# A change to a kernel

A Trainium2 kernel in Tile. Each change is traced through the code before it is run; then its result is given, and at the end why.

## The inputs

From the reference program:

~~~python
D_MODEL = 1024
BATCH = 1
SEQ = 256
DEPTH = 2
N_EVEN = (DEPTH + 1) // 2
N_ODD = DEPTH // 2
D_FF = 2816
RMS_EPS = 1e-6
MIX_WIDTH = D_MODEL
GMLP_WIDTH = MIX_WIDTH // 2
GMLP_GROUPS = 4
GMLP_GROUP_DIM = GMLP_WIDTH // GMLP_GROUPS
GMLP_CHUNK = 128
MOBA_WIDTH = MIX_WIDTH - GMLP_WIDTH
MOBA_HEAD_DIM = 128
MOBA_HEADS = MOBA_WIDTH // MOBA_HEAD_DIM
MOBA_BLOCK = 256
MOBA_TOPK = 3
MOBA_Q_CHUNK = 64
ROPE_THETA = 500000.0
ROT_DIM = MOBA_HEAD_DIM // 4
HYB_IN_WIDTH = 2 * GMLP_WIDTH + 3 * MOBA_WIDTH
CONV_WIDTH = 3
CONV_DIM = D_MODEL
NEG_INF = -1e30
kernel_name = 'hybrid_gmlp_moba_shortconv_macaron'
_drawn_inputs = setup_inputs
def setup_inputs(seed: int = 0) -> dict:
    key = jax.random.key(seed)
    ks = jax.random.split(key, 16)
    def nrm(k, shape, fan_in):
        return jax.random.normal(k, shape, jnp.float32) * (fan_in ** -0.5)
    def gain(k, shape):
        return 1.0 + 0.02 * jax.random.normal(k, shape, jnp.float32)
    return {
        'x': jax.random.normal(ks[0], (BATCH, SEQ, D_MODEL), jnp.float32),
        'positions': jnp.broadcast_to(jnp.arange(SEQ, dtype=jnp.int32)[None, :], (BATCH, SEQ)),
        'ffn_norm': gain(ks[1], (DEPTH, 2, D_MODEL)),
        'ffn_w_gate': nrm(ks[2], (DEPTH, 2, D_MODEL, D_FF), D_MODEL),
        'ffn_w_up': nrm(ks[3], (DEPTH, 2, D_MODEL, D_FF), D_MODEL),
        'ffn_w_down': nrm(ks[4], (DEPTH, 2, D_FF, D_MODEL), D_FF),
        'mix_norm': gain(ks[5], (DEPTH, D_MODEL)),
        'hyb_w_in': nrm(ks[6], (N_EVEN, D_MODEL, HYB_IN_WIDTH), D_MODEL),
        'gmlp_v_norm': gain(ks[7], (N_EVEN, GMLP_WIDTH)),
        'gmlp_w_s': nrm(ks[8], (N_EVEN, GMLP_GROUPS, GMLP_CHUNK, GMLP_CHUNK), GMLP_CHUNK),
        'gmlp_b_s': 1.0 + 0.1 * jax.random.normal(ks[9], (N_EVEN, GMLP_GROUPS, GMLP_CHUNK), jnp.float32),
        'hyb_w_out': nrm(ks[10], (N_EVEN, MIX_WIDTH, D_MODEL), MIX_WIDTH),
        'conv_w_in': nrm(ks[11], (N_ODD, D_MODEL, 3 * CONV_DIM), D_MODEL),
        'conv_w': nrm(ks[12], (N_ODD, CONV_WIDTH, CONV_DIM), CONV_WIDTH),
        'conv_w_out': nrm(ks[13], (N_ODD, CONV_DIM, D_MODEL), CONV_DIM),
        'final_norm': gain(ks[14], (D_MODEL,)),
    }
def setup_inputs(seed=0):
    import zlib
    import numpy as np
    out = dict(_drawn_inputs(seed))
    spreads = {}
    factors = {'ffn_norm': 2.903, 'gmlp_v_norm': 24.603, 'final_norm': 8.257, 'gmlp_b_s': 3.157}
    for name, (base, spread) in spreads.items():
        noise = np.random.default_rng([zlib.crc32(name.encode()), seed]).standard_normal(out[name].shape)
        drawn = base * np.exp(spread * noise) if base else spread * noise
        out[name] = jnp.asarray(drawn.astype(out[name].dtype))
    for name, factor in factors.items():
        out[name] = (out[name] * factor).astype(out[name].dtype)
    return out
~~~

## The kernel

This version passes the check below. Parts that the changes do not touch are left out, as marked.

~~~python
import math
from contextlib import ExitStack
import numpy as np
import concourse.bass as bass
import concourse.tile as tile
from concourse import mybir
from concourse._compat import with_exitstack
F32 = mybir.dt.float32
FR = mybir.dt.float32r
I32 = mybir.dt.int32
AF = mybir.ActivationFunctionType
ALU = mybir.AluOpType
AX = mybir.AxisListType
PSUM = bass.MemoryType.PSUM
P = 128
S = 256
NT = S // P
D = 1024
KB = D // P
FF = 2816
FB = FF // P
EPS = 1e-6
H = 4
# ... lines 24 to 74 stand in the diff
    def next(self, later=False):
        i = self.used
        self.used += 1
        if not later:
            self.catch_up()
        parts = self.parts.pop(i)
        return parts["whi"], parts["wlo"]
@with_exitstack
def block_kernel(ctx: ExitStack, tc: tile.TileContext, a, out):
    nc = tc.nc
    const = ctx.enter_context(tc.tile_pool(name="const", bufs=1))
    wpool = ctx.enter_context(tc.tile_pool(name="w", bufs=1))
# ... lines 87 to 136 stand in the diff
                            pattern=[[-1, P]], channel_multiplier=1)
    ones = const.tile([P, P], F32, name="ones")
    nc.vector.memset(ones, 1.0)
    causal = const.tile([P, NT * P], F32, name="causal")
# ... lines 141 to 143 left out
    warm = const.tile([P, 1], F32, name="warm")
    gains = {}
    def gain_rows(dma, sources):
        rows = act.tile([P, P], F32, tag="rows", bufs=2, name="rows")
        nc.vector.memset(rows, 0.0)
        r0 = 0
        for _, v in sources:
# ... lines 151 to 157 stand in the diff
            c = 0
            for name, v in sources:
                gains[name] = g[:, c:c + v.shape[0]]
                c += v.shape[0]
        return columns
    def gain(name, i):
        return gains[name][:, i:i + 1]
    def mm_t(dst, w, x, start, stop):
# ... lines 166 to 171 stand in the diff
        nc.tensor.matmul(dst[:, :S], whi, x[:, S:], start=False, stop=False, skip_group_check=True)
        nc.tensor.matmul(dst[:, :S], wlo, x[:, :S], start=False, stop=stop, skip_group_check=True)
    def mm_n(dst, x, w, start, stop):
        (whi, wlo), (xhi, xlo) = w, x
        nc.tensor.matmul(dst, xhi, whi, start=start, stop=False, skip_group_check=True)
        nc.tensor.matmul(dst, xhi, wlo, start=False, stop=False, skip_group_check=True)
        nc.tensor.matmul(dst, xlo, whi, start=False, stop=stop, skip_group_check=True)
    def rsqrt(dst, src, scale, bias=EPS):
        n = src.shape[-1]
        def tmp(name, dtype=F32):
            return act.tile([P, n], dtype, tag=f"rs_{name}{n}", bufs=1, name=f"rs_{name}")
        v, h, q, z = tmp("v"), tmp("h", I32), tmp("q"), tmp("z")
        nc.vector.tensor_scalar(v, src, scale, bias, op0=ALU.mult, op1=ALU.add)
        nc.vector.tensor_scalar(h, v.bitcast(I32), 1, None, op0=ALU.logical_shift_right)
        nc.vector.tensor_scalar(h, h, -1.0, float(0x5F1FFFF9), op0=ALU.mult, op1=ALU.add)
        y = h.bitcast(F32)
        k = 0.375
        nc.vector.scalar_tensor_tensor(q, y, -0.703952253 * k, y, op0=ALU.mult, op1=ALU.mult)
        nc.vector.tensor_tensor(q, q, v, op=ALU.mult)
        nc.vector.scalar_tensor_tensor(z, q, 0.703952253 * 2.38924456 * k, y, op0=ALU.add, op1=ALU.mult)
        nc.vector.scalar_tensor_tensor(q, z, 1.0 / (k * k), z, op0=ALU.mult, op1=ALU.mult)
        nc.vector.tensor_tensor(q, q, v, op=ALU.mult)
        nc.vector.scalar_tensor_tensor(q, q, -10.0 / 3.0, q, op0=ALU.add, op1=ALU.mult)
        nc.vector.scalar_tensor_tensor(dst, q, 5.0, z, op0=ALU.add, op1=ALU.mult)
    def rsqrt_root(dst, src, scale, bias):
        v, q, y = (act.tile([P, 1], F32, tag=f"rr_{name}", bufs=1, name=f"rr_{name}") for name in "vqy")
        nc.scalar.activation(y, src, AF.Sqrt, scale=scale, bias=bias)
        nc.vector.tensor_scalar(v, src, scale, bias, op0=ALU.mult, op1=ALU.add)
# ... lines 200 to 202 left out
        nc.vector.scalar_tensor_tensor(dst, q, 1.5, y, op0=ALU.add, op1=ALU.mult)
    def half(t, b):
        return t[:, b * S:(b + 1) * S]
    xT = [const.tile([P, 2 * S], F32, name=f"xT{c}") for c in range(KB // 2)]
    class Norm:
        def __init__(self, gain_of):
            self.gain_of = gain_of
            self.x = [None] * KB
            self.acc = act.tile([P, 2 * S], F32, tag="acc", bufs=1, name="acc")
            self.sums = self.rstd = self.rbc = None
        def parts(self, c, src):
# ... lines 214 to 217 left out
            for b in range(2):
                d = 2 * c + b
                hi, lo = half(self.x[d], 0), half(self.x[d], 1)
                nc.vector.scalar_tensor_tensor(lo, half(src, b), self.gain_of(d), hi.bitcast(F32),
                                               op0=ALU.mult, op1=ALU.subtract)
        def squares(self, c):
            if c == 0:
                nc.scalar.activation(self.acc, xT[c], AF.Square)
            else:
                sq = act.tile([P, 2 * S], F32, tag="sq", bufs=2, name="sq")
                nc.scalar.activation(sq, xT[c], AF.Square)
                nc.vector.tensor_tensor(self.acc, self.acc, sq, op=ALU.add)
            if c == KB // 2 - 1:
                self.sums = act.tile([P, S], F32, tag="sums", bufs=1, name="sums")
                nc.vector.tensor_tensor(self.sums, half(self.acc, 0), half(self.acc, 1), op=ALU.add)
        def column(self):
            m = misc()
            for t in range(NT):
                nc.tensor.matmul(m[:, t:t + 1], self.sums[:, t * P:(t + 1) * P], ones[:, :1], start=True, stop=True)
# ... lines 237 to 250 stand in the diff
            norm.parts(c, xT[c])
    def pair(t):
        return t.rearrange("p (b s) -> p b s", b=2)
    def big(name, dtype=F32):
        return act.tile([P, 2, 512], dtype, tag="h", bufs=11, name=name)
    def split(src, j, late=False):
        x = big(f"hx{j}", FR)
        hi, lo = x[:, :, :S], x[:, :, S:]
        nc.scalar.activation(hi, pair(src), AF.Copy)
        def low():
            nc.vector.tensor_tensor(lo, pair(src), hi.bitcast(F32), op=ALU.subtract)
        if late:
            W.afterwards(low)
        else:
            low()
        return [x[:, b] for b in range(2)]
    def copied(p, tag):
        r = act.tile([P, 2 * S], F32, tag=tag, bufs=2, name=tag)
        nc.scalar.activation(pair(r), p, AF.Copy)
        return r
    def added(p, tag):
        r = copied(p[:, :, S:], tag)
        nc.vector.tensor_tensor(pair(r), pair(r), p[:, :, :S], op=ALU.add)
        return r
    def by_token(x, row, tag):
        r = x if len(x.shape) == 2 else act.tile([P, 2 * S], F32, tag=tag, bufs=2, name=tag)
        nc.vector.tensor_tensor(pair(r), pair(x) if len(x.shape) == 2 else x, row.to_broadcast([P, 2, S]),
                                op=ALU.mult)
        return r
    def wcol(w, k, c):
        return w[0][:, k, c * P:(c + 1) * P], w[1][:, k, c * P:(c + 1) * P]
    def t_step(tiles, k, x, start, stop, mm=mm_t):
        for w, p in tiles:
            for b in range(2):
# ... lines 285 to 356 stand in the diff
    small = {}
    def load_small():
        small["turn"] = gain_rows(nc.sync, [
            ("mix", a["mix_norm"].rearrange("l (b p) -> (l b) p", p=P)),
            ("vn", a["gmlp_v_norm"].rearrange("l (b p) -> (l b) p", p=P)),
            ("cw", a["conv_w"].rearrange("l i (b p) -> (l i b) p", p=P))])
        pos = small["pos"] = const.tile([P, NT], I32, name="pos_i")
        nc.sync.dma_start(pos, a["positions"][0].rearrange("(t p) -> p t", p=P))
# ... lines 365 to 373 stand in the diff
                                pattern=[[0, H], [-1, P]], channel_multiplier=1)
    def v3(x):
        return x.rearrange("p (t i) -> p t i", t=NT)
    def angles():
        n = NT * HALF
        def tmp(name):
            return const.tile([P, n], F32, name=name)
        posf = const.tile([P, NT, 1], F32, name="posf")
        nc.vector.tensor_copy(posf[:, :, 0], small["pos"])
        ang, k, kh, kl = tmp("ang"), tmp("ang_k"), tmp("ang_kh"), tmp("ang_kl")
        nc.vector.tensor_tensor(v3(ang), posf.to_broadcast([P, NT, HALF]),
                                small["invf"][:, None, :].to_broadcast([P, NT, HALF]), op=ALU.mult)
# ... lines 386 to 403 left out
    def sines():
        ang, ng = small["ang"]
        sn, cs = (const.tile([P, NT * HALF], F32, name=name) for name in ("sin1", "cos1"))
        nc.scalar.activation(sn, ang, AF.Sin)
        nc.scalar.activation(cs, ng, AF.Sin)
        small["sc"] = sn, cs
    def tables():
        sn, cs = small["sc"]
        cc = const.tile([P, NT, 1, 2, HALF], F32, name="cos2")
        ss = const.tile([P, NT, 1, 2, HALF], F32, name="sin2")
        for j in range(2):
            nc.vector.tensor_copy(cc[:, :, 0, j], v3(cs))
        nc.vector.tensor_scalar(ss[:, :, 0, 0], v3(sn), -1.0, None, op0=ALU.mult)
        nc.vector.tensor_copy(ss[:, :, 0, 1], v3(sn))
# ... lines 418 to 427 stand in the diff
    xin = act.tile([P, NT, D], F32, tag="xn", bufs=1, name="xin")
    x_src = a["x"][0].rearrange("(t p) d -> p t d", p=P)
    def load_x(c):
        nc.sync.dma_start(xin[:, :, c * S:(c + 1) * S], x_src[:, :, c * S:(c + 1) * S])
    load_x(0)
    for c in range(KB // 2):
        W.load_piece(0, 2 * c, 2 * c + 2)
# ... lines 435 to 441 stand in the diff
    turn()
    norm = Norm(lambda d: gain("ffn", d))
    turned = []
    def turn_x(c, p):
        for b in range(2):
            for t in range(NT):
                nc.tensor.transpose(p[:, b * S + t * P:b * S + (t + 1) * P],
                                    xin[:, t, (2 * c + b) * P:(2 * c + b + 1) * P], ident)
        turned.append(p)
    def prepare(c):
        s, e = 2 * c, 2 * c + 2
        W.high(0, s, e)
        W.low(0, s, e)
        norm.parts(c, turned[c])
        W.high(1, s, e)
        W.low(1, s, e)
    for c in range(2):
        turn_x(c, misc())
# ... lines 460 to 466 stand in the diff
                turn_x(c, p[:, c - 2])
            for c in range(2, KB // 2):
                prepare(c)
    for _ in opened:
# ... lines 471 to 489 stand in the diff
        for c in range(2):
            w = W.next()
            for kk in range(4):
                k = 4 * c + kk
                for t in range(NT):
                    mm_n(p[:, t], tuple(half(norm.x[k], j)[:, t * P:(t + 1) * P] for j in range(2)),
                         (w[0][:, kk], w[1][:, kk]), k == 0, k == KB - 1)
            if c == 0 and mid is not None:
                mid()
        return p
    def scaled(p, name, func=AF.Copy):
        r = big(name)
# ... lines 502 to 504 left out
    def rotary(xs):
        cc, ss = small["rot"]
        for t, x in enumerate(xs):
# ... lines 508 to 510 left out
            tb = act.tile([P, H, 2, HALF], F32, tag="rot_b", bufs=2, name="rot_b")
            nc.vector.tensor_tensor(ta, rot, cc[:, t].to_broadcast([P, H, 2, HALF]), op=ALU.mult)
            for j in range(2):
                nc.vector.tensor_tensor(tb[:, :, j], rot[:, :, 1 - j], ss[:, t, :, j].to_broadcast([P, H, HALF]),
                                        op=ALU.mult)
            nc.vector.tensor_tensor(rot, ta, tb, op=ALU.add)
    def heads_t(xs, name):
        r, p = big(name), ps()
        for t, x in enumerate(xs):
            for h in range(H):
                nc.tensor.transpose(p[:, t, h * P:(h + 1) * P], x[:, h * P:(h + 1) * P], ident)
        for t in range(NT):
            nc.scalar.activation(r[:, t], p[:, t], AF.Copy)
# ... lines 524 to 535 stand in the diff
        state["qt"] = heads_t(state["q"], "qT")
    vg_ps = project(take_k)
    q_t, k_t = state["qt"], heads_t(state["k"], "kT")
    vg = scaled(vg_ps, "vg", AF.Gelu_apprx_tanh)
    ssq = act.tile([P, NT], F32, tag="ssq", name="ssq")
    for t in range(NT):
        junk = act.tile([P, 512], F32, tag="ev_g", bufs=2, name="junk")
# ... lines 543 to 545 left out
    def scores():
        s0p, s1p = misc(), ps()
# ... lines 548 to 556 left out
        for pr, sp, t, n in ((pr0[:, 0], s0p, 0, 4), (pr1[:, 0], s1p[:, 0], 1, 2), (pr1[:, 1], s1p[:, 1], 1, 2)):
# ... lines 558 to 565 left out
            for h in range(n):
                nc.scalar.activation(pr[:, h], pr[:, h], AF.Exp, bias=mx[:, h:h + 1], scale=sc,
                                     accum_out=sm[:, h:h + 1])
            groups.append((t, n, pr, sm))
        r2 = act.tile([P, NT], F32, tag="vrstd", name="vrstd")
        rsqrt(r2, ssq, 1.0 / 512)
        for t in range(NT):
            nc.vector.tensor_scalar(vg[t], vg[t], r2[:, t:t + 1], None, op0=ALU.mult)
    def normalize():
        for t, n, pr, sm in groups:
# ... lines 576 to 589 stand in the diff
    v_sb = scaled(v_ps, "v")
    pt_ab, pt_c = big("pt_ab"), big("pt_c")
    pt_a = [pt_ab[:, c].rearrange("p (h k) -> p h k", h=2) for c in range(2)]
    pt_b = pt_c[:, 0].rearrange("p (h k) -> p h k", h=H)
    p = misc()
    for h in range(H):
        nc.tensor.transpose(p[:, h * P:(h + 1) * P], groups[0][2][:, h], ident)
    for c in range(2):
        nc.vector.tensor_copy(pt_a[c][:, :, :P], p[:, c * S:(c + 1) * S].rearrange("p (h k) -> p h k", h=2))
    p = ps()
# ... lines 600 to 608 left out
    def mix():
# ... lines 610 to 616 left out
                    nc.tensor.matmul(p[:, o:o + P], vg[n][:, g * P:(g + 1) * P], small["wt"][:, g],
                                     start=True, stop=True)
        for c in range(2):
            p, m = m_ps[:, c], ms[:, c]
            for b in range(2):
                g = 2 * c + b
                nc.vector.scalar_tensor_tensor(
                    half(m, b).rearrange("p (n t) -> p n t", n=NT), half(p, b).rearrange("p (n t) -> p n t", n=NT),
                    gain("vn", g), small["b"][:, g:g + 1].to_broadcast([P, NT, P]), op0=ALU.mult, op1=ALU.add)
            mixed.append(m)
    heads = []
    def attend():
        o_ps = [misc(), misc()]
        for c in range(2):
            p = o_ps[c]
            for b in range(2):
                h = 2 * c + b
                hs = slice(h * P, (h + 1) * P)
                nc.tensor.matmul(half(p, b), v_sb[0][:, hs], pt_a[c][:, b], start=True, stop=False)
# ... lines 636 to 642 stand in the diff
    nxt = Norm(lambda d: gain("ffn", KB + d))
    out_projection(cat, nxt, (0, 1, 4, 5, 6, 7, 2, 3))
    norm = nxt
    nxt = Norm(lambda d: gain("ffn", 2 * KB + d))
    ffn(norm, nxt)
    norm = nxt
    nxt = Norm(lambda d: gain("mix", KB + d))
    ffn(norm, nxt)
    norm = nxt
    conv = []
    def convolve(c, cp, xp, r2):
        z = act.tile([P, 2, S + 2], F32, tag="z", bufs=2, name="z")
# ... lines 655 to 660 left out
        for i in (1, 0):
            for b in range(2):
                d = 2 * c + b
                nc.vector.scalar_tensor_tensor(half(y, b), z[:, b, i:i + S], gain("cw", i * KB + d), half(y, b),
                                               op0=ALU.mult, op1=ALU.add)
        nc.vector.tensor_tensor(pair(y), pair(y), norm.rbc2, op=ALU.mult)
        return y
    def conv_pair():
        return t_pair(norm.x, mm=mm_s)[:, :, :S]
    first = []
    for p, tag in zip(open_pairs(norm.x, mm=mm_s), ("ev_g", "ev_u")):
        first.append(copied(p[:, :, :S], tag))
    W.catch_up()
# ... lines 674 to 679 stand in the diff
    for c in range(KB // 2):
        if c == 0:
            cn = copied(conv_pair(), "ev_g")
            W.flush()
            y = convolve(c, cp, xp, r2bc)
        nc.vector.tensor_tensor(pair(y), bp, pair(y), op=ALU.mult)
        conv += split(y, f"v{c}")
        if c < KB // 2 - 1:
            cp, xp = cn if c == 0 else conv_pair(), conv_pair()
            y = convolve(c + 1, cp, xp, r2bc)
            bp = conv_pair()
# ... lines 691 to 698 stand in the diff
    def back():
        for c in range(2):
            p2 = ps()
            for t in range(NT):
                p = p2[:, t]
                for j in range(4):
                    src = xT[2 * c + j // 2][:, (j % 2) * S + t * P:(j % 2) * S + (t + 1) * P]
                    nc.tensor.transpose(p[:, j * P:(j + 1) * P], src, ident)
# ... lines 707 to 713 stand in the diff
            mm_n(y, tuple(half(h[f], j)[:, ts_] for j in range(2)), (w[0][:, f - f0, lo:hi], w[1][:, f - f0, lo:hi]),
                 f == 0, f == FB - 1)
    def finish(y, t, lo, hi, part):
        o = xn[:, t, lo:hi]
        nc.vector.scalar_tensor_tensor(o, y, 0.5, o, op0=ALU.mult, op1=ALU.add)
        junk = act.tile([P, 512], F32, tag="ev_g", bufs=2, name="junk")
        nc.scalar.activation(junk[:, :hi - lo], o, AF.Square, accum_out=part)
    def gained(t, lo, hi):
        nc.vector.tensor_tensor(xn[:, t, lo:hi], xn[:, t, lo:hi], g_bc[:, lo:hi], op=ALU.mult)
    sums = [act.tile([P, 4], F32, tag="ssq_f", bufs=2, name=f"ssq_f{t}") for t in range(NT)]
    base = [act.tile([P, 1], F32, tag="base", bufs=2, name=f"base{t}") for t in range(NT)]
    rf = [act.tile([P, 1], F32, tag="rfin", bufs=2, name=f"rfin{t}") for t in range(NT)]
    blocks = [range(f, min(f + 4, FB)) for f in range(0, FB, 4)]
    p0, p1 = ps(), ps()
    y0 = [p0[:, t] for t in range(NT)]
# ... lines 729 to 737 stand in the diff
                finish(y0[t], t, 0, 512, sums[t][:, 0:1])
                nc.vector.tensor_scalar(base[t], sums[t][:, 0:1], 1.0 / D, EPS, op0=ALU.mult, op1=ALU.add)
                gained(t, 0, 512)
# ... lines 741 to 747 stand in the diff
            for fs, w in last:
                down(y, w, fs[0], fs, t, lo - 512, hi - 512)
            finish(y, t, lo, hi, sums[t][:, 1 + j:2 + j])
            if hi < D:
                nc.vector.scalar_tensor_tensor(base[t], sums[t][:, 1 + j:2 + j], 1.0 / D, base[t],
                                               op0=ALU.mult, op1=ALU.add)
                gained(t, lo, hi)
            else:
                rsqrt_root(rf[t], sums[t][:, 1 + j:2 + j], 1.0 / D, base[t])
                o = act.tile([P, 512], F32, tag="sq", bufs=2, name="out_a")
                nc.scalar.activation(o, xn[:, t, :512], AF.Copy, scale=rf[t])
                nc.sync.dma_start(out[0, t * P:(t + 1) * P, :512], o)
                o = act.tile([P, 512], F32, tag="ev_u", bufs=2, name="out_b")
# ... lines 761 to 783 left out
~~~

## The check

Each version is built for the chip and then run in the instruction-level simulator with its race detector on. The run must end, and the outputs must be finite and agree with the reference within bounds. A version can fail by a data race, a semaphore race, a deadlock, NaN or inf, wrong values, a read of memory that it has not written, or a refusal by the build. The simulator fills memory that was never written with NaN and refuses most reads of bytes that still belong to an earlier tile. Tile gives a tile its slot at its first write; tiles of one tag take their slots in the order in which the code first writes them, while other ready work may be reordered; a deadlock over slots is found when the kernel is built.

## Change 1, to the kernel above

~~~diff
--- before.py
+++ after.py
@@ -24,51 +24,69 @@
 HD = 128
 HALF = 16
 NEG = -1e30
-RAW_BUFS = 3
-W_BUFS = 4
-AHEAD = W_BUFS - 1
+RAW_BUFS = 5
+HI_BUFS = 4
+LO_BUFS = 3
+AHEAD = 3
+ORDER = "nnsnsnsnssnsnssnsnssnsnssn"
+class Item:
+    def __init__(self, loads, split, sums=(), drop=None):
+        self.loads, self.sums, self.split = loads, sums, split
+        self.drop = [split] if drop is None else drop
 class Weights:
-    def __init__(self, nc, pool, sources):
-        self.nc, self.pool, self.src = nc, pool, sources
+    def __init__(self, nc, pool, items):
+        self.nc, self.pool, self.items = nc, pool, items
+        self.src = [load for item in items for load in item.loads]
+        self.shapes = {name: tuple(src.shape) for name, src in self.src if src is not None}
         self.loaded = self.highs = self.lows = self.used = 0
         self.raw, self.parts, self.queue = {}, {}, []
+        self.free = [f"raw{i}" for i in range(RAW_BUFS)]
     def load_piece(self, i, s, e):
-        src = self.src[i]
-        _, a, b = src.shape
-        if i not in self.raw:
-            self.raw[i] = self.pool.tile([P, a, b], F32, tag="raw", bufs=RAW_BUFS, name=f"raw{i}")
+        name, src = self.src[i]
+        if name not in self.raw:
+            tag = self.free.pop(0)
+            shape = list(src.shape) if src is not None else [P, 4, 512]
+            self.raw[name] = self.pool.tile(shape, F32, tag=tag, bufs=1, name="raw"), tag
             self.loaded = i + 1
-        self.nc.sync.dma_start(self.raw[i][:, s:e], src[:, s:e])
+        if src is not None:
+            self.nc.sync.dma_start(self.raw[name][0][:, s:e], src[:, s:e])
     def load(self):
-        while self.loaded < min(len(self.src), self.lows + RAW_BUFS):
-            i = self.loaded
-            self.load_piece(i, 0, self.src[i].shape[1])
+        while self.loaded < len(self.src) and self.free:
+            src = self.src[self.loaded][1]
+            self.load_piece(self.loaded, 0, 0 if src is None else src.shape[1])
+    def tile(self, i):
+        return self.raw[self.items[i].split][0]
     def part(self, i, tag):
-        _, a, b = self.src[i].shape
         parts = self.parts.setdefault(i, {})
         if tag not in parts:
-            parts[tag] = self.pool.tile([P, a, b], FR, tag=tag, bufs=W_BUFS, name=f"{tag}{i}")
+            parts[tag] = self.pool.tile(list(self.tile(i).shape), FR, tag=tag,
+                                        bufs=HI_BUFS if tag == "whi" else LO_BUFS, name=f"{tag}{i}")
         return parts[tag]
+    def sum(self, i):
+        for dst, x, y, op in self.items[i].sums:
+            self.nc.vector.tensor_tensor(self.raw[dst][0], self.raw[x][0], self.raw[y][0], op=op)
     def high(self, i, s, e):
-        self.nc.scalar.activation(self.part(i, "whi")[:, s:e], self.raw[i][:, s:e], AF.Copy)
+        self.nc.scalar.activation(self.part(i, "whi")[:, s:e], self.tile(i)[:, s:e], AF.Copy)
         self.highs = i + 1
     def low(self, i, s, e):
-        hi, lo = self.part(i, "whi"), self.part(i, "wlo")
-        self.nc.vector.tensor_tensor(lo[:, s:e], self.raw[i][:, s:e], hi[:, s:e].bitcast(F32), op=ALU.subtract)
+        hi, lo, raw = self.part(i, "whi"), self.part(i, "wlo"), self.tile(i)
+        self.nc.vector.tensor_tensor(lo[:, s:e], raw[:, s:e], hi[:, s:e].bitcast(F32), op=ALU.subtract)
         self.lows = i + 1
-        if e == self.src[i].shape[1]:
-            del self.raw[i]
+        if e == raw.shape[1]:
+            for name in self.items[i].drop:
+                self.free.append(self.raw.pop(name)[1])
             self.load()
     def afterwards(self, fn):
         self.queue.append(fn)
     def catch_up(self):
-        n = min(len(self.src), self.used + AHEAD)
+        n = min(len(self.items), self.used + AHEAD)
         while self.highs < n:
-            self.high(self.highs, 0, self.src[self.highs].shape[1])
-        self.flush(min(len(self.src), self.used + AHEAD - 1))
+            self.sum(self.highs)
+            self.high(self.highs, 0, self.tile(self.highs).shape[1])
+        self.flush(min(len(self.items), self.used + AHEAD - 1))
     def flush(self, n=None):
         while self.lows < (self.highs if n is None else n):
-            self.low(self.lows, 0, self.src[self.lows].shape[1])
+            self.low(self.lows, 0, self.tile(self.lows).shape[1])
         queue, self.queue = self.queue, []
         for fn in queue:
             fn()
@@ -87,50 +105,78 @@
     act = ctx.enter_context(tc.tile_pool(name="act", bufs=1))
     psum = ctx.enter_context(tc.tile_pool(name="psum", bufs=1, space=PSUM))
     ctx.enter_context(tc.manual_schedule())
-    def ps():
-        return psum.tile([P, 2, 512], F32, tag="ps", bufs=3, name="ps")
-    def misc():
-        return psum.tile([P, 512], F32, tag="misc", bufs=2, name="misc")
+    turns = {"ps": 0, "m": 0}
+    def ps(i=None):
+        if i is None:
+            i = turns["ps"] = (turns["ps"] + 1) % 3
+        return psum.tile([P, 2, 512], F32, tag=f"ps{i}", bufs=1, name="ps")
+    def misc(i=None):
+        if i is None:
+            i = turns["m"] = (turns["m"] + 1) % 2
+        return psum.tile([P, 512], F32, tag=f"m{i}", bufs=1, name="misc")
     def cols(w):
         return w.rearrange("(kb p) c -> p kb c", p=P)
-    def ffn_sources(l, s, natural):
+    names = iter(range(1 << 20))
+    def chunk(src):
+        name = next(names)
+        return Item([(name, src)], name)
+    def plain_unit(g, u, c):
+        for w in (g, u):
+            for k in range(0, KB, 4):
+                yield chunk(w[:, k:k + 4, c])
+    def sum_unit(g, u, c):
+        b11, b12, b21, b22, t = (next(names) for _ in range(5))
+        lo, hi = slice(0, 4), slice(4, 8)
+        yield Item([(b11, g[:, lo, c])], b11, drop=[])
+        yield Item([(b12, u[:, lo, c]), (t, None)], t, [(t, b11, b12, ALU.subtract)])
+        yield Item([(b22, u[:, hi, c])], b11, [(b12, b12, b22, ALU.add), (b11, b11, b12, ALU.subtract)], drop=[])
+        yield Item([], b22)
+        yield Item([], b12)
+        yield Item([(b21, g[:, hi, c])], b21, drop=[])
+        yield Item([], b11, [(b11, b11, b21, ALU.add)], drop=[b11, b21])
+    def unit_cols(j):
+        return slice(256 + j * 512, 256 + (j + 1) * 512)
+    def ffn_items(l, s, natural):
         g, u, d = (cols(a[n][l, s]) for n in ("ffn_w_gate", "ffn_w_up", "ffn_w_down"))
-        for p in range(FB // 2):
-            yield g[:, :, p * 256:(p + 1) * 256]
-            yield u[:, :, p * 256:(p + 1) * 256]
+        yield chunk(g[:, :, :256])
+        yield chunk(u[:, :, :256])
+        plain = (i for j in (0, 2, 4) for i in plain_unit(g, u, unit_cols(j)))
+        sums = (i for j in (1, 3) for i in sum_unit(g, u, unit_cols(j)))
+        for c in ORDER:
+            yield next(plain if c == "n" else sums)
         if natural:
             for c in range(2):
                 for f in range(0, FB, 4):
-                    yield d[:, f:min(f + 4, FB), c * 512:(c + 1) * 512]
+                    yield chunk(d[:, f:min(f + 4, FB), c * 512:(c + 1) * 512])
         else:
             for dp in range(KB // 2):
                 for f in range(0, FB, 8):
-                    yield d[:, f:min(f + 8, FB), dp * 256:(dp + 1) * 256]
-    def all_sources():
-        yield from ffn_sources(0, 0, False)
+                    yield chunk(d[:, f:min(f + 8, FB), dp * 256:(dp + 1) * 256])
+    def all_items():
+        yield from ffn_items(0, 0, False)
         w = cols(a["hyb_w_in"][0])
         u = 0
         for c in (2, 3, 1, None, 4, None):
             if c is None:
-                yield w[:, :, u * 256:(u + 1) * 256]
+                yield chunk(w[:, :, u * 256:(u + 1) * 256])
                 u += 1
             else:
                 for k in range(0, KB, 4):
-                    yield w[:, k:k + 4, c * 512:(c + 1) * 512]
+                    yield chunk(w[:, k:k + 4, c * 512:(c + 1) * 512])
         w = cols(a["hyb_w_out"][0])
         for c in range(4):
-            yield w[:, :, c * 256:(c + 1) * 256]
-        yield from ffn_sources(0, 1, False)
-        yield from ffn_sources(1, 0, False)
+            yield chunk(w[:, :, c * 256:(c + 1) * 256])
+        yield from ffn_items(0, 1, False)
+        yield from ffn_items(1, 0, False)
         w = cols(a["conv_w_in"][0])
         for c in range(4):
             for part in (1, 2, 0):
-                yield w[:, :, part * 1024 + c * 256:part * 1024 + (c + 1) * 256]
+                yield chunk(w[:, :, part * 1024 + c * 256:part * 1024 + (c + 1) * 256])
         w = cols(a["conv_w_out"][0])
         for c in range(4):
-            yield w[:, :, c * 256:(c + 1) * 256]
-        yield from ffn_sources(1, 1, True)
-    W = Weights(nc, wpool, list(all_sources()))
+            yield chunk(w[:, :, c * 256:(c + 1) * 256])
+        yield from ffn_items(1, 1, True)
+    W = Weights(nc, wpool, list(all_items()))
     ident = const.tile([P, P], F32, name="ident")
     nc.gpsimd.memset(ident, 0.0)
     nc.gpsimd.affine_select(out=ident, in_=ident, compare_op=ALU.not_equal, fill=1.0, base=0,
@@ -151,7 +197,7 @@
             dma.dma_start(rows[r0:r0 + v.shape[0]], v)
             r0 += v.shape[0]
         def columns():
-            m = misc()
+            m = misc(1)
             nc.tensor.transpose(m[:, :P], rows, ident)
             g = const.tile([P, r0], F32, name=f"gains_{sources[0][0]}")
             nc.vector.tensor_copy(g, m[:, :r0])
@@ -166,6 +212,14 @@
         whi, wlo = w
         nc.tensor.matmul(dst, whi, x, start=start, stop=False, skip_group_check=True)
         nc.tensor.matmul(dst[:, :S], wlo, x[:, :S], start=False, stop=stop, skip_group_check=True)
+    def mm_run(dst, ws, xs, start, stop):
+        n = len(xs)
+        for k in range(0, n, 2):
+            for i in (k, k + 1):
+                nc.tensor.matmul(dst, ws[i][0], xs[i], start=start and i == 0, stop=False, skip_group_check=True)
+            for i in (k, k + 1):
+                nc.tensor.matmul(dst[:, :S], ws[i][1], xs[i][:, :S], start=False, stop=stop and i == n - 1,
+                                 skip_group_check=True)
     def mm_s(dst, w, x, start, stop):
         whi, wlo = w
         nc.tensor.matmul(dst[:, :S], whi, x[:, :S], start=start, stop=False, skip_group_check=True)
@@ -237,14 +291,17 @@
             self.rstd = act.tile([P, NT], F32, tag="rstd", bufs=1, name="rstd")
             rsqrt(self.rstd, m[:, :NT], 1.0 / D)
         def broadcast(self):
+            diag = act.tile([P, NT, P], F32, tag="diag", bufs=1, name="diag")
+            for t in range(NT):
+                nc.vector.tensor_scalar(diag[:, t], ident, self.rstd[:, t:t + 1], None, op0=ALU.mult)
             m = misc()
-            nc.tensor.matmul(m[:, :S], ones, self.sums, start=True, stop=True)
+            nc.tensor.matmul(m[:, :S], ones, diag.rearrange("p t i -> p (t i)"), start=True, stop=True)
             self.rbc = act.tile([P, 1, S], F32, tag="rbc", bufs=1, name="rbc")
-            rsqrt(self.rbc[:, 0], m[:, :S], 1.0 / D)
+            nc.scalar.activation(self.rbc[:, 0], m[:, :S], AF.Copy)
             self.rbc2 = self.rbc.to_broadcast([P, 2, S])
-    def residual(norm, y, scale, halves=2):
+    def residual(norm, y, scale):
         for c in y:
-            for b in range(halves):
+            for b in range(2):
                 nc.vector.scalar_tensor_tensor(pair(xT[c]), y[c][:, :, b * S:(b + 1) * S], scale, pair(xT[c]),
                                                op0=ALU.mult, op1=ALU.add)
         for c in y:
@@ -285,72 +342,161 @@
                 mm(p[:, b], wcol(w, k, b), x, start, stop)
     def open_pairs(xs, order=range(KB), mm=mm_t):
         tiles = [(W.next(later=i > 0), ps()) for i in range(2)]
-        W.flush()
+        W.flush(W.used + 1)
         order = list(order)
         for k in order:
             t_step(tiles, k, xs[k], k == order[0], k == order[-1], mm)
         return [p for _, p in tiles]
-    def t_pair(xs, mid=None, mm=mm_t):
+    def t_pair(xs, mid=None, mm=None):
         w, p = W.next(), ps()
         for b in range(2):
             if b and mid is not None:
                 mid()
+            if mm is None:
+                mm_run(p[:, b], [wcol(w, k, b) for k in range(len(xs))], xs, True, True)
+                continue
             for k in range(len(xs)):
                 mm(p[:, b], wcol(w, k, b), xs[k], k == 0, k == len(xs) - 1)
         return p
     def out_projection(h, norm, order):
-        ys = open_pairs(h, order, mm_s)
+        ys = open_pairs(h, order)
         W.catch_up()
-        residual(norm, dict(enumerate(ys)), 1.0, 1)
+        residual(norm, dict(enumerate(ys)), 1.0)
         done = range(2)
         for c in range(2, KB // 2):
-            y = t_pair(h, mm=mm_s)
+            y = t_pair(h)
             for d in done:
                 norm.squares(d)
-            residual(norm, {c: y}, 1.0, 1)
+            residual(norm, {c: y}, 1.0)
             done = [c]
         norm.squares(c)
+    def sums_of(norm):
+        xg = [big(f"xg{k}") for k in range(2)]
+        for d in range(KB):
+            nc.scalar.activation(xg[d // 4].rearrange("p a (b s) -> p (a b) s", b=2)[:, d % 4],
+                                 half(xT[d // 2], d % 2), AF.Copy, scale=norm.gain_of(d))
+        def x(t, k):
+            return xg[k].rearrange("p a (b s) -> p (a b) s", b=2)[:, :, t * P:(t + 1) * P]
+        tmp = [big(f"xs{i}") for i in range(2)]
+        f = [tmp[i // 2][:, i % 2].rearrange("p (b i) -> p b i", b=4) for i in range(4)]
+        nc.vector.tensor_tensor(f[0], x(1, 1), x(1, 0), op=ALU.subtract)
+        nc.vector.scalar_tensor_tensor(f[1], f[0], -1.0, x(0, 0), op0=ALU.mult, op1=ALU.subtract)
+        nc.vector.tensor_tensor(f[2], x(0, 1), f[1], op=ALU.add)
+        nc.vector.tensor_tensor(f[3], x(1, 0), x(0, 0), op=ALU.subtract)
+        parts = []
+        for i in range(4):
+            r = big(f"xp{i}", FR)
+            src = tmp[i // 2][:, i % 2]
+            nc.scalar.activation(r[:, 0], src, AF.Copy)
+            nc.vector.tensor_tensor(r[:, 1], src, r[:, 0].bitcast(F32), op=ALU.subtract)
+            parts.append([[r[:, j, k * P:(k + 1) * P] for j in range(2)] for k in range(4)])
+        return parts
+    room = {}
     def ffn(norm, nxt, hooks=None, opened=None):
-        h = []
+        h = [None] * FB
+        later = []
         def gated(g, u):
             s, v = (by_token(x, norm.rbc, tag) for x, tag in ((g, "ev_g"), (u, "ev_u")))
             nc.scalar.activation(s, s, AF.Silu)
             nc.vector.tensor_tensor(v, s, v, op=ALU.mult)
-            h.extend(split(v, len(h), True))
-        def block_pair(p, tag):
-            if not opened or p > 3:
-                return added(t_pair(norm.x), tag)
-            y = t_pair(norm.x, mm=mm_s)[:, :, :S]
-            return copied(y, tag) if p == 1 else y
-        if opened:
-            g0, u0 = (copied(p[:, :, :S], tag) for p, tag in zip(opened, ("ev_g", "ev_u")))
-        else:
-            g0, u0 = (added(p, tag) for p, tag in zip(open_pairs(norm.x), ("ev_g", "ev_u")))
+            h[:2] = split(v, 0, True)
+        def turned(v, f):
+            def turn(q):
+                m = misc(1)
+                for b in range(2):
+                    for t in range(NT):
+                        o = (2 * q + b) * P
+                        nc.tensor.transpose(m[:, b * S + t * P:b * S + (t + 1) * P], v[t][:, o:o + P], ident)
+                h[f + 2 * q:f + 2 * q + 2] = split(m, f + 2 * q)
+            later.extend([lambda: None, lambda: turn(0), lambda: turn(1)])
+        def x_at(t, d):
+            return tuple(half(norm.x[d], j)[:, t * P:(t + 1) * P] for j in range(2))
+        def times(u, t, dst, src):
+            nc.vector.scalar_tensor_tensor(dst, u, norm.rstd[:, t:t + 1], src, op0=ALU.mult, op1=ALU.mult)
+        def silu(dst, g, t):
+            nc.scalar.activation(dst, g, AF.Silu, scale=norm.rstd[:, t:t + 1])
+        def plain(f):
+            s = []
+            for j in range(2):
+                p = ps(1 + j)
+                for i in range(2):
+                    w = W.next()
+                    for kk in range(4):
+                        for t in range(NT):
+                            mm_n(p[:, t], x_at(t, 4 * i + kk), (w[0][:, kk], w[1][:, kk]), i + kk == 0, i + kk == 4)
+                    if i and j == 0:
+                        for t in range(NT):
+                            s.append(act.tile([P, 512], F32, tag="ev_g", bufs=2, name="s"))
+                            silu(s[t], p[:, t], t)
+                    if i and j == 1:
+                        v = [act.tile([P, 512], F32, tag="ev_u", bufs=2, name="v") for t in range(NT)]
+                        for t in range(NT):
+                            times(p[:, t], t, v[t], s[t])
+                        turned(v, f)
+                    yield
+        def summed(f, xs):
+            p, b = ps(0), misc(0)
+            a, c = p[:, 0], p[:, 1]
+            if "sums" not in room:
+                room["sums"] = act.tile([P, 4, 512], F32, tag="xn", bufs=1, name="r")
+            p1, q15, q16, s0 = (room["sums"][:, i] for i in range(4))
+            def product(dst, x, first, last):
+                w = W.next()
+                for kk in range(4):
+                    mm_n(dst, x(kk), (w[0][:, kk], w[1][:, kk]), first and kk == 0, last and kk == 3)
+            def add(dst, x, y):
+                nc.vector.tensor_tensor(dst, x, y, op=ALU.add)
+            product(a, lambda k: x_at(0, k), True, True)
+            nc.scalar.activation(p1, a, AF.Copy)
+            yield
+            product(c, lambda k: xs[0][k], True, True)
+            add(q15, p1, c)
+            yield
+            product(b, lambda k: xs[1][k], True, True)
+            add(q16, p1, b)
+            yield
+            product(c, lambda k: xs[2][k], False, True)
+            add(q16, q16, c)
+            yield
+            product(b, lambda k: xs[3][k], False, True)
+            add(q15, q15, b)
+            yield
+            product(a, lambda k: x_at(0, 4 + k), False, True)
+            silu(s0, a, 0)
+            times(q16, 0, q16, s0)
+            yield
+            product(b, lambda k: x_at(1, 4 + k), False, True)
+            add(p1, p1, b)
+            silu(p1, p1, 1)
+            times(q15, 1, q15, p1)
+            turned([q16, q15], f)
+            yield
+        ps_pairs = opened or open_pairs(norm.x)
+        xs = sums_of(norm)
+        g0, u0 = (added(p, tag) for p, tag in zip(ps_pairs, ("ev_g", "ev_u")))
         W.catch_up()
-        for p in range(1, FB // 2):
-            g = block_pair(p, "ev_g")
-            if p == 1:
-                if opened:
-                    W.flush()
-                norm.broadcast()
-                if not opened:
-                    gated(g0, u0)
-            u = block_pair(p, "ev_u")
-            if p == 1 and opened:
-                W.flush()
-                gated(g0, u0)
-            gated(g, u)
-            if hooks and p in hooks:
-                hooks[p]()
+        norm.column()
+        norm.broadcast()
+        gated(g0, u0)
+        steps = {"n": (i for j in (0, 2, 4) for i in plain(2 + 4 * j)),
+                 "s": (i for j in (1, 3) for i in summed(2 + 4 * j, xs))}
+        for i, kind in enumerate(ORDER):
+            next(steps[kind])
+            if later:
+                later.pop(0)()
+            if hooks and i in hooks:
+                hooks[i]()
         if nxt is None:
-            return h
+            return h, later
         for c in range(KB // 2):
             y = ps()
             for f0 in range(0, FB, 8):
                 w = W.next()
                 for b in range(2):
-                    for f in range(f0, min(f0 + 8, FB)):
-                        mm_t(y[:, b], wcol(w, f - f0, b), h[f], f == 0, f == FB - 1)
+                    if later:
+                        later.pop(0)()
+                    n = min(8, FB - f0)
+                    mm_run(y[:, b], [wcol(w, i, b) for i in range(n)], h[f0:f0 + n], f0 == 0, f0 + n == FB)
             residual(nxt, {c: y}, 0.5)
             nxt.squares(c)
         return None
@@ -365,9 +511,9 @@
         invf = small["invf"] = const.tile([P, HALF], F32, name="invf")
         nc.sync.dma_start(invf, bass.AP(tensor=a["inv_freq"].tensor, offset=a["inv_freq"].offset,
                                         ap=[[0, P], [1, HALF]]))
-        w_s = small["w"] = const.tile([P, H, P], F32, name="w_s")
+        w_s = small["w"] = act.tile([P, H, P], F32, tag="sq", bufs=2, name="w_s")
         nc.sync.dma_start(w_s, a["gmlp_w_s"][0].rearrange("g t s -> t g s"))
-        b_bc = small["b"] = const.tile([P, H, P], F32, name="b_bc")
+        b_bc = small["b"] = act.tile([P, H, P], F32, tag="z", bufs=2, name="b_bc")
         nc.sync.dma_start(b_bc, bass.AP(tensor=a["gmlp_b_s"].tensor, offset=a["gmlp_b_s"].offset,
                                         ap=[[0, P], [P, H], [1, P]]))
         nc.gpsimd.affine_select(out=w_s, in_=w_s, compare_op=ALU.is_ge, fill=0.0, base=0,
@@ -418,10 +564,10 @@
         small["rot"] = cc, ss
     def turn_small():
         small["turn"]()
-        wp = misc()
+        wp = misc(1)
         for g in range(H):
             nc.tensor.transpose(wp[:, g * P:(g + 1) * P], small["w"][:, g], ident)
-        w_t = small["wt"] = const.tile([P, H, P], F32, name="w_t")
+        w_t = small["wt"] = act.tile([P, H, P], F32, tag="z", bufs=2, name="w_t")
         nc.scalar.activation(w_t.rearrange("p g t -> p (g t)"), wp, AF.Copy)
     turn = gain_rows(nc.scalar, [("ffn", a["ffn_norm"].rearrange("l s (b p) -> (l s b) p", p=P))])
     nc.scalar.activation(warm, ones[:, :1], AF.Silu)
@@ -435,7 +581,7 @@
         for j in ((1,), (2, 3), (), ())[c]:
             load_x(j)
         W.load_piece(1, 2 * c, 2 * c + 2)
-    W.load_piece(2, 0, KB)
+    W.load_piece(2, 0, 4)
     m = misc()
     for _ in range(6):
         nc.tensor.matmul(m[:, :P], ones, ones, start=True, stop=True)
@@ -460,7 +606,7 @@
         prepare(c)
     opened = [(tuple(W.part(i, tag) for tag in ("whi", "wlo")), ps()) for i in range(2)]
     for k in range(KB):
-        t_step(opened, k, norm.x[k], k == 0, k == KB - 1, mm_s)
+        t_step(opened, k, norm.x[k], k == 0, k == KB - 1)
         if k == 1:
             p = ps()
             for c in range(2, KB // 2):
@@ -471,19 +617,18 @@
         W.next(later=True)
     for c in (2, 3):
         nc.vector.tensor_copy(xT[c], turned[c])
-    W.high(2, 0, KB)
-    W.low(2, 0, KB)
+    W.high(2, 0, 4)
+    W.low(2, 0, 4)
     for c in (0, 1):
         nc.scalar.activation(xT[c], turned[c], AF.Copy)
     for c in range(KB // 2):
         norm.squares(c)
-    W.high(3, 0, KB)
-    W.low(3, 0, KB)
+    W.high(3, 0, 4)
     def start_hybrid():
         sines()
         turn_small()
     nxt = Norm(lambda d: gain("mix", d))
-    ffn(norm, nxt, {5: load_small, 7: angles, 8: start_hybrid, 9: tables}, [p for _, p in opened])
+    ffn(norm, nxt, {8: load_small, 15: angles, 20: start_hybrid, 21: tables}, [p for _, p in opened])
     norm = nxt
     def project(mid=None):
         p = ps()
@@ -524,12 +669,12 @@
         return [r[:, t] for t in range(NT)]
     q_ps = project()
     norm.column()
+    norm.broadcast()
     state = {}
     def take_q():
         state["q"] = scaled(q_ps, "q")
         rotary(state["q"])
     k_ps = project(take_q)
-    norm.broadcast()
     def take_k():
         state["k"] = scaled(k_ps, "k")
         rotary(state["k"])
@@ -576,14 +721,13 @@
             nc.vector.reciprocal(sm[:, :n], sm[:, :n])
             nc.vector.tensor_tensor(pr, pr, sm[:, :n, None].to_broadcast([P, n, (t + 1) * P]), op=ALU.mult)
     def gate(p):
-        u = act.tile([P, 2 * S], F32, tag="ev_u", bufs=2, name="u")
-        nc.vector.tensor_tensor(pair(u), p[:, :, :S], norm.rbc2, op=ALU.mult)
+        u = by_token(added(p, "ev_u"), norm.rbc, "ev_u")
         nc.scalar.activation(u, u, AF.Gelu_apprx_tanh)
         return u
     def gated(c, u):
         nc.vector.tensor_tensor(mixed[c], mixed[c], u, op=ALU.mult)
         return split(mixed[c], f"c{c}")
-    u_ps = t_pair(norm.x, scores, mm=mm_s)
+    u_ps = t_pair(norm.x, scores)
     u0 = gate(u_ps)
     normalize()
     v_ps = project()
@@ -636,7 +780,7 @@
                 nc.tensor.matmul(p[:, b * S + P:(b + 1) * S], v_sb[1][:, hs], pt_b[:, h], start=False, stop=True)
         for c in range(2):
             heads.extend(split(o_ps[c], f"c{c + 2}"))
-    u_ps = t_pair(norm.x, mix, mm=mm_s)
+    u_ps = t_pair(norm.x, mix)
     cat = gated(0, u0)
     attend()
     cat += gated(1, gate(u_ps)) + heads
@@ -674,6 +818,7 @@
     cp, xp = first[0], pair(first[1])
     bp = pair(copied(conv_pair(), "ev_u"))
     W.flush()
+    norm.column()
     norm.broadcast()
     r2bc = act.tile([P, S], F32, tag=f"rs_v{S}", bufs=1, name="r2bc")[:, None, :]
     nc.vector.tensor_tensor(r2bc, norm.rbc, norm.rbc, op=ALU.mult)
@@ -691,8 +836,7 @@
     nxt = Norm(lambda d: gain("ffn", 3 * KB + d))
     out_projection(conv, nxt, range(KB))
     norm = nxt
-    xn = act.tile([P, NT, D], F32, tag="xn", bufs=1, name="xn")
-    g_bc = const.tile([P, D], F32, name="g_bc")
+    g_bc = act.tile([P, D], F32, tag="gb", bufs=1, name="g_bc")
     def load_final():
         nc.sync.dma_start(g_bc, bass.AP(tensor=a["final_norm"].tensor, offset=a["final_norm"].offset,
                                         ap=[[0, P], [1, D]]))
@@ -707,7 +851,9 @@
             for t in range(NT):
                 p = p2[:, t]
                 nc.vector.tensor_copy(xn[:, t, c * 512:(c + 1) * 512], p)
-    h = ffn(norm, None, {3: load_final, 5: back})
+    h, later = ffn(norm, None, {8: load_final})
+    xn = act.tile([P, NT, D], F32, tag="xn", bufs=1, name="xn")
+    back()
     def down(y, w, f0, fs, t, lo, hi):
         ts_ = slice(t * P, (t + 1) * P)
         for f in fs:
@@ -729,9 +875,11 @@
     for fs in blocks:
         w = W.next()
         for t in range(NT):
+            if later:
+                later.pop(0)()
             down(y0[t], w, fs[0], fs, t, 0, 512)
     y1 = [[(p1[:, 0], 512, 1024)], [(misc(), 512, 768), (misc(), 768, 1024)]]
-    for fs in blocks[:2]:
+    for fs in blocks[:3]:
         w = W.next()
         if fs[0] == 0:
             for t in range(NT):
@@ -741,7 +889,7 @@
         for t in range(NT):
             for y, lo, hi in y1[t]:
                 down(y[:, :hi - lo], w, fs[0], fs, t, lo - 512, hi - 512)
-    last = [(fs, W.next()) for fs in blocks[2:]]
+    last = [(fs, W.next()) for fs in blocks[3:]]
     for t in range(NT):
         for j, (y, lo, hi) in enumerate(y1[t]):
             y = y[:, :hi - lo]
~~~

### Trace

1. Hunks in order.
 - `Weights`: five raw tags `raw0..4` (bufs=1), `whi` 4 slots, `wlo` 3, `Item` with in-place `sums` and `drop`.
 - `ps`/`misc`: tags `ps0..2` and `m0..1`, bufs=1, rotated or named.
 - Items: `plain_unit`, `sum_unit`, `ORDER`.
 - `mm_run`: pairs of hi, then of lo matmuls.
 - `broadcast`: diagonal of `rstd` through `ones`. `residual`: always two halves.
 - `t_pair`, `open_pairs`, `out_projection`: full 512-wide products.
 - `ffn`: `sums_of` (8 tiles of tag `h`), `plain`, `summed`, delayed `turned`; `room["sums"]` on tag `xn`.
 - `w_s`, `b_bc`, `w_t`, `g_bc` move from const to tags `sq`, `z`, `z`, `gb`.
 - Start, hybrid, conv: lows, hooks, `column` before `broadcast`.
 - Tail: `xn` and `back()` after `ffn`, leftover `later`, `blocks[:3]`.

2. Algebra of `summed`. Write A for x by (token half, k half), B11/B21 for gate lo/hi, B12/B22 for up lo/hi. `f` gives xs0=A22-A21, xs1=A21-A22-A11, xs2=A12+xs1, xs3=A21-A11. The split weights are B11; B11-B12; T=B11-B12-B22 (`b12` becomes B12+B22 first); B22; B12+B22; B21; T+B21.
 - q16 = A11B11 + xs1·T + xs0(B11-B12) + xs2·B22. The A21 and A22 terms cancel, leaving A11B12+A12B22: up, token half 0.
 - q15 = A11B11 + xs0(B11-B12) + xs1·T + xs3(B12+B22) = A21B12+A22B22: up, half 1.
 - a = A11B11+A12B21: gate, half 0.
 - p1+b = A11B11 + xs1·T + xs3(B12+B22) + A22(T+B21) = A21B11+A22B21: gate, half 1.
 `silu(s0, a, 0)` with q16 and `silu(p1, p1, 1)` with q15 pair correctly, and `turned([q16, q15], f)` is in token order.

3. Accumulation across reads. `product(c, ..., False, True)` starts with start=False. Is the old sum kept? `a`, `c` and `b` each own a bank, and no other start falls in those banks during a unit: `plain` uses `ps(1)`, `ps(2)`, and turns and `turn_small` use `misc(1)`. The Trainium skill's PSUM page says a matmul without first_mm adds where the bit is set, and allows a synchronised read mid-group. The adds hold. Each DVE operation takes at most one PSUM input.

4. Can an in-place sum destroy data a pending low still needs? `next()` of item i raises highs through i+3, then lows through i+2. So at sum(p), low(p-2) is issued and low(p-1) may be pending. Sum 3 overwrites `b11`, split by unit item 1, and `b12`, not yet split; item 2 split `t`. Sum 7 overwrites `b11`, split four unit items before. No sum writes the tile its predecessor split.

5. Is every raw tile present by then? Live tiles are loads through p minus drops through p-2. ORDER position 4: b11, n2, b12, t = 4. Position 6: b11, b12, n3, b22 = 4. Position 8: b11, b12, b22, n4 = 4. Position 13: b11, b21, n6 = 3. Position 16: b11', n7, b12', t' = 4. Position 20: b11', b12', b22', n9 = 4. Five tags suffice. ORDER has 12 n and 14 s, matching 3×4 and 2×7.

6. Split slots. At `next()` of i, whi i+3 takes the slot of i-1 and wlo i+2 takes that of i-1, whose matmuls are already written. `open_pairs` flushes to `W.used + 1` = i+3, so wlo holds i..i+2 only. Conv's full `W.flush()` follows a completed `conv_pair`. The tail's `last` holds three items against three wlo slots. At the start, low(3) waits until `catch_up` after the opened matmuls. These counts close.

7. Tag `h`, 11 slots. `sums_of` writes xg 2, xs 2, xp 4. Then gated gives 1, the plain turns at positions 6-7 bring 3, summed at 14-15 bring 5, plain at 17-18 bring 7. With 4 xp that is 11. The eighth h tile comes at position 25; the last xp read is the fifth s of unit two, position 21. So it fits exactly.

8. Are h blocks there when read? After position 25 `later` holds turn(1) of h[14:18], a no-op, and two turns for 18..21. In the down loop f0=0 pops two and f0=8 pops two; f0=16 reads 16..21 after that. h[14:16] came at position 25, before f0=8. In the natural tail, four pops happen by the second block and 16 is first read in the fifth.

9. Smaller tags. `w_s` on `sq` lives from hook 8 to 20, with no `squares` between. `b_bc` and `w_t` fill the two `z` slots until `mix`; convolve's z comes later. `column` sets `rstd` before `broadcast` at all three sites, and `ones` times the diagonal gives rstd per token on every partition. `gate` adds both halves, as the 512-wide product needs. `mm_run` gets 8, 8 and 6 blocks, all even.

10. Rotated PSUM in the hybrid: q A, k B, vg C, qT A, kT B, u C, s1p A, v B, pt C, second u A, m_ps B. Each reuse follows the previous holder's printed evacuation, or rests on line 557's omitted neighbours for s1p. No held tag is requested.

11. SBUF: raw +16 KiB, wlo -8, const -10, `gb` +4, `diag` +1, and three of the 256-wide rsqrt temporaries -3. The net is about 0.

12. Tag `xn`, bufs=1. The last ffn returns with turn(1) of unit two pending, which reads q16 and q15 in `room["sums"]`. Then `back()` writes the new `xn`, before that turn is written in the code. Is this a slot cycle? The DVE copy into `xn` waits for the turn's PE transposes. On PE, ahead of them, stand only `back`'s transposes into two different ps tags, which need no copy to finish. The pop comes before `down(y0[t], ...)`. The transposes need `m1`, whose previous split (position 25) precedes `back` on DVE and ACT, and q data already final. The first block's low was issued two items ahead. So PE reaches the read while DVE waits, and then the slot frees. There is no cycle between queues; only a build that demanded slots strictly in text order would stop here.

13. Weighing. Arithmetic, raw life, PSUM holds and h slots close. The riskiest access is `tensor_copy(xn[...])` in `back()` against the pending `turn(1)`; `later.pop(0)()` ahead of the first `down` lets PE run the read without the copy. The remaining doubt is a slot deadlock at the build under `manual_schedule`, with omitted lines a smaller one. The forecast is a pass.

Verdict before the run: it passes the check (chance of passing: 66 in 100).

### Result

The version passed the check. It also gave the right result on a Trainium2 chip.

## Why change 1 passed

A near version deadlocked:

~~~text
DeadlockException: Deadlock detected!
Tile r_747 (needed by I-766, InstActivation from kernel.py::448) is waiting for a slot of tag 'xn' of pool 'act' (bufs=1); all of that tag's slots are held by r_418.
Tile raw_781 (needed by I-782, InstDMACopy from kernel.py::52) is waiting for a slot of tag 'raw2' of pool 'w' (bufs=1); all of that tag's slots are held by raw_678.
Tile misc_811 (needed by I-812, InstMatmult from kernel.py::408) is waiting for a slot of tag 'm1' of pool 'psum' (bufs=1); all of that tag's slots are held by misc_767.
If the tiles on a line above must be live at the same time, raise bufs= for their tag or give some of them another tag.
[cut]
~~~

From that version to this one:

~~~diff
--- before.py
+++ after.py
@@ -198,5 +198,5 @@
             r0 += v.shape[0]
         def columns():
-            m = misc()
+            m = misc(1)
             nc.tensor.transpose(m[:, :P], rows, ident)
             g = const.tile([P, r0], F32, name=f"gains_{sources[0][0]}")
@@ -392,4 +392,5 @@
             parts.append([[r[:, j, k * P:(k + 1) * P] for j in range(2)] for k in range(4)])
         return parts
+    room = {}
     def ffn(norm, nxt, hooks=None, opened=None):
         h = [None] * FB
@@ -437,6 +438,7 @@
             p, b = ps(0), misc(0)
             a, c = p[:, 0], p[:, 1]
-            r = act.tile([P, 4, 512], F32, tag="xn", bufs=1, name="r")
-            p1, q15, q16, s0 = (r[:, i] for i in range(4))
+            if "sums" not in room:
+                room["sums"] = act.tile([P, 4, 512], F32, tag="xn", bufs=1, name="r")
+            p1, q15, q16, s0 = (room["sums"][:, i] for i in range(4))
             def product(dst, x, first, last):
                 w = W.next()
@@ -563,5 +565,5 @@
     def turn_small():
         small["turn"]()
-        wp = misc()
+        wp = misc(1)
         for g in range(H):
             nc.tensor.transpose(wp[:, g * P:(g + 1) * P], small["w"][:, g], ident)
@@ -878,5 +880,5 @@
             down(y0[t], w, fs[0], fs, t, 0, 512)
     y1 = [[(p1[:, 0], 512, 1024)], [(misc(), 512, 768), (misc(), 768, 1024)]]
-    for fs in blocks[:2]:
+    for fs in blocks[:3]:
         w = W.next()
         if fs[0] == 0:
@@ -888,5 +890,5 @@
             for y, lo, hi in y1[t]:
                 down(y[:, :hi - lo], w, fs[0], fs, t, lo - 512, hi - 512)
-    last = [(fs, W.next()) for fs in blocks[2:]]
+    last = [(fs, W.next()) for fs in blocks[3:]]
     for t in range(NT):
         for j, (y, lo, hi) in enumerate(y1[t]):
~~~

The easiest place to break is the hand-over between the two summed units. Unit one ends at position 13, where `turned` queues a no-op and two turns, popped after steps 13, 14 and 15. Unit two starts at position 14 with `nc.scalar.activation(p1, a, AF.Copy)`, while both turns still have to read `q16` and `q15`.

The near version made a new `r` in each unit on the one `xn` slot. I-766, an activation that fits this copy, waits for the slot held by r_418. The first turn's ACT split is queued behind it. So misc_767 (likely that turn's tile) keeps `m1`, and I-812 (likely the second turn's transpose) cannot run; r_418 is never released. The raw2 wait is likely a consequence of the blocked split work.

`if "sums" not in room:` keeps one tile for all units. The new write then depends only on the `p1` region, last read in step 13. `add(q15, p1, c)` overwrites `q15` at position 16, after the turn issued at 15. The deciding rule comes from the message: a new tile of a bufs=1 tag waits for its predecessor's release. The code shows the remaining accessors and the queue order.

The trace in hindsight. The forecast was right. The gap is in scope: step 12 decided the case by tracing `xn` against the pending turn only at the tail, where the copy is on DVE and the turn's `m1` predecessor was split earlier. It did not trace position 14, where ACT both writes the new unit's `p1` and must evacuate `m1`; there the shared `room["sums"]` is the protection. Recounts of steps 5, 7, 8 and 11 agree: at most four live raw tiles, 7 + 4 = 11 `h` tiles, four pending pops, net growth 0. Step 10 rested partly on left-out lines. The pass settles the slot-deadlock doubt of steps 12 and 13; the chip result was right too.

To carry over. When work that reads a single-slot tile is deferred past the next unit's start, check whether that unit allocates the tag anew, and whether the engine blocked on its first write must also evacuate the PSUM tile that the deferred readers need.
